# A change to a kernel

A Trainium2 kernel in raw Bass. Each change is traced through the code before it is run; then its result is given, and at the end why.

## The inputs

From the reference program:

~~~python
D_MODEL = 1024
BATCH = 1
SEQ = 512
DEPTH = 1
D_MIX = D_MODEL
D_LRU = D_MIX // 2
LRU_HEADS = 8
LRU_HEAD_DIM = D_LRU // LRU_HEADS
CONV_WIDTH = 4
LRU_C = 8.0
D_FOURIER = D_MIX - D_LRU
FOURIER_GROUPS = 4
FOURIER_GROUP_DIM = D_FOURIER // FOURIER_GROUPS
D_IN_PROJ = 2 * D_LRU + D_FOURIER
N_EXPERTS = 16
CAPACITY_FACTOR = 2
D_FF_EXPERT = 2 * D_MODEL
EPS = 1e-6
CHUNK = 64
LEFT_CHUNKS = 8
BAND_CHUNKS = LEFT_CHUNKS + 1
BAND = BAND_CHUNKS * CHUNK
N_HEADS = 8
HEAD_DIM = 64
ATTN_WIDTH = N_HEADS * HEAD_DIM
MAX_REL = 128
N_REL = CHUNK + MAX_REL
ATTN_SCALE = 1.0 / math.sqrt(HEAD_DIM)
NEG_INF = -1e30
SSM_WIDTH = 512
SSM_GROUP = 16
SSM_GROUPS = SSM_WIDTH // SSM_GROUP
SSM_STATE = 64
DT_MIN = 0.001
DT_MAX = 0.1
NORM_EPS = 1e-6
IN_COLS = 4 * ATTN_WIDTH + 2 * SSM_WIDTH + 2 * D_MODEL
SPLITS = list(np.cumsum([ATTN_WIDTH, ATTN_WIDTH, ATTN_WIDTH, ATTN_WIDTH, SSM_WIDTH, SSM_WIDTH, D_MODEL])[:])
_drawn_inputs = setup_inputs
def setup_inputs(seed=0):
    out = dict(first_inputs(seed))
    for name, value in second_inputs(seed + 1).items():
        if name != "x":
            out[name + "_2"] = value
    return out
def setup_inputs(seed=0):
    import zlib
    import numpy as np
    out = dict(_drawn_inputs(seed))
    spreads = {}
    factors = {'norm1_g': 3.136,
     'conv_b': 2.914,
     'lru_ba_f': 8.0,
     'lru_bx_f': 8.0,
     'lru_ba_b': 8.0,
     'lru_bx_b': 8.0,
     'norm2_g': 3.665,
     'normf_g': 2.712,
     'norm_gain_2': 8.0,
     'rel_bias_2': 8.0,
     'ssm_a_re_2': 64.0,
     'ssm_a_im_2': 64.0,
     'ssm_log_dt_2': 64.0,
     'ssm_b_re_2': 64.0,
     'ssm_b_im_2': 64.0,
     'ssm_c_re_2': 64.0,
     'ssm_c_im_2': 64.0,
     'b_glu_2': 53.947,
     'gate_bias_2': 40.359,
     'final_gain_2': 7.792}
    for name, (base, spread) in spreads.items():
        noise = np.random.default_rng([zlib.crc32(name.encode()), seed]).standard_normal(out[name].shape)
        drawn = base * np.exp(spread * noise) if base else spread * noise
        out[name] = __import__('jax').numpy.asarray(drawn.astype(out[name].dtype))
    for name, factor in factors.items():
        out[name] = (out[name] * factor).astype(out[name].dtype)
    return out
~~~

## The kernel

This version passes the check below. Parts that the changes do not touch are left out, as marked.

~~~python
from contextlib import ExitStack
import numpy as np
import concourse.bass as bass
from concourse import mybir
f32, f32r = mybir.dt.float32, mybir.dt.float32r
ALU = mybir.AluOpType
ACT = mybir.ActivationFunctionType
AX = mybir.AxisListType.X
P = 128
S = 512
D = 1024
TT = S // P
KT = D // P
LRU = D // 2
CT = LRU // P
CONV = 4
CONV_LEFT = CONV // 2
NE = 16
CAP = 2 * S // NE
FF = 2 * D
EPS = 1e-6
GELU_C = 0.7978845608028654
GELU_A = 0.044715
# ... lines 24 to 41 left out
UNIT = 2048
RING = 12
RING2 = 3
B1_UNITS = 12
WIDE = 2 * UNIT
# ... lines 47 to 54 left out
TINY = -float(np.finfo(np.float32).tiny)
# ... lines 56 to 59 left out
MOE_END = B1_UNITS + NE * E_UNITS
COLS = [("g1", KT), ("g2", KT), ("gb2", KT), ("conv_w", CONV * CT), ("conv_b", CT),
# ... lines 62 to 73 left out
class Jobs:
    def __init__(self, bank_full, unit_used):
        self.bank_full, self.unit_used = bank_full, unit_used
        self.uses, self.told, self.of, self.turn = [0] * 8, [0] * 8, {}, 0
    def add(self, name, bank=None, unit=None):
# ... lines 79 to 84 left out
        else:
            end = (self.unit_used, unit + 1)
        self.of[name] = (bank, self.uses[bank], end)
# ... lines 88 to 94 left out
def build(nc, x, cols_d, cst_d, wbd_d, w_in, dft_s, earlier_d, w_out, w_gate, w_up, w_down, gf_d, w_in2, relp,
          bc_d, w_glu, w_ao, w_so, w_out2, gfin_d, out, u_dram, y_dram, x_dram, l_dram):
    with ExitStack() as ctx:
        base = (nc.sbuf_base + 31) // 32 * 32
        ends = {}
        def area(name, off, *shape, parts=P, dtype=f32):
            n = int(np.prod(shape))
            assert off >= 0 and off + n <= SBUF, (name, off + n)
            ends[name] = off + -(-n // 8) * 8
            v = nc.alloc_sbuf_tensor_at(name, [P, n], dtype, offset=base + 4 * off)[0:parts, :]
            if len(shape) == 1:
                return v
            letters = "abcd"[:len(shape)]
            return v.rearrange(f"p ({' '.join(letters)}) -> p {' '.join(letters)}",
                               **dict(zip(letters[1:], shape[1:])))
# ... lines 110 to 115 left out
        wide = [area(f"wide{s}", s * WIDE, WIDE) for s in range(WIDE_RING)]
        xres = area("xres", RING * UNIT, TT, D)
        nrm = area("nrm", ends["xres"], TT, D)
        hT = area("hT", ends["nrm"], KT, S)
        hT_hi = area_r("hT_hi", ends["nrm"], KT, S)
        hT_lo = area_r("hT_lo", ends["xres"], KT, S)
        added, turned_rows = nrm, xres
        hT_lo2 = area_r("hT_lo2", RING * UNIT, KT, S)
        extra = area("extra", ends["xres"], WIDE)
        cols = area("cols", ends["hT"], NCOLS)
        cst = area("cst", ends["cols"], NCST)
        stat = area("stat", ends["cst"], 64)
        hbias = area("hbias", ends["stat"], 3 * KT)
        eps = stat[:, 63:64]
        slot_row = area("slot_row", ends["hbias"], 1, dtype=mybir.dt.uint32)
        Z = ends["slot_row"]
        ident, dft, slotrow = cst[:, 0:P], cst[:, P:3 * P], cst[:, 3 * P:3 * P + CAP]
        group_of = cst[:, 3 * P + CAP:NCST]
# ... lines 134 to 147 stand in the diff
        hi_b1 = [ring_r[9], ring_r[5], ring_r[11], area_r("hi_out", ends["nrm"] + CT * S, UNIT)]
        mix_hi = [hT_hi[:, g, :] for g in range(CT)] + [area_r(f"mix_hi{g}", 3 * UNIT + g * S, S) for g in range(CT)]
        mix_lo = area_r("mix_lo", Z, 2 * CT, S)
        hi_dft = area_r("hi_dft", ends["gt"], NDFT)
        fold = area("fold", ends["hi_dft"], CT, HALF)
        sin_part = area("sin_part", ends["hi_dft"], CT, HB)
        swapped = area("swapped", max(ends["fold"], ends["sin_part"]), S)
        gate_bias = area("gate_bias", ends["swapped"], 4 * CT)
        kpos = area("kpos", ends["gate_bias"], 2 * CT)
        kneg = area("kneg", ends["kpos"], 2 * CT)
        four_hi = area_r("four_hi", 0, 2, 2, CT, P)
        four_lo = area_r("four_lo", ends["four_hi"], 2, 2, CT, P)
        mid_hi = area_r("mid_hi", ends["four_lo"], CT, P)
        mid_lo = area_r("mid_lo", ends["mid_hi"], CT, P)
        aff = area("aff", Z, TT, NE + 2)
        posT = area("posT", ends["aff"], TT, NE + 2)
        sel = area("sel", ends["posT"], TT, CAP)
        gsel = area("gsel", ends["sel"], TT, 2, CAP)
# ... lines 166 to 180 left out
        lent = area("lent", ends["xinT"], WIDE)
        assert ends["lent"] == ends["eo"]
        first_rows = area("first_rows", ends["gsel"], 512)
        early = [area(f"early{EARLY - 1}", ends["nrm"], WIDE)]
        early += [last_early, area("early0", ends["eo"], WIDE)]
# ... lines 186 to 196 left out
        att_a = area("att_a", ends["xres"], 10 * P)
# ... lines 198 to 203 left out
        pT = area("pT", Z, 10 * P)
        gfin = area("gfin", Z, D)
# ... lines 206 to 251 left out
        unit_used = sem("unit_used")
# ... lines 253 to 262 left out
        square_sum, root_mean, normed = sem("square_sum"), sem("root_mean"), sem("normed")
# ... lines 264 to 266 left out
        swap_in, decay_ready, gate_squared = sem("swap_in"), sem("decay_ready"), sem("gate_squared")
        conv_ready, acts_ready, m2_ready, root_ready, lru_done = (
            sem("conv_ready"), sem("acts_ready"), sem("m2_ready"), sem("root_ready"), sem("lru_done"))
        gelu_in, gelu_tanh, gt_free = sem("gelu_in"), sem("gelu_tanh"), sem("gt_free")
        soft_in, soft_out, aff_ready, pos_ready = (
            sem("soft_in"), sem("soft_out"), sem("aff_ready"), sem("pos_ready"))
        earlier_in, sel_ready, gsel_ready, tanh_ready, act_ready = (
            sem("earlier_in"), sem("sel_ready"), sem("gsel_ready"), sem("tanh_ready"), sem("act_ready"))
# ... lines 275 to 295 left out
        jobs = Jobs(bank_full, unit_used)
        for k in range(KT):
            jobs.add(f"xT{k}", k)
        order_b1 = [("in", 0), ("in", 1), ("in", 2), ("in", 3), ("lru", 0), ("in", 4), ("in", 5), ("lru", 1), ("in", 6),
                    ("in", 7), ("lru", 2), ("in", 8)] + [("four", c) for c in range(2)] + [("mid", 0)] + [
            ("in", 9), ("in", 10), ("lru", 3)] + [("mix", g) for g in range(CT)] + [("in", 11)]
# ... lines 302 to 304 left out
        for what, n in order_b1:
# ... lines 306 to 310 left out
            elif what == "lru":
                for i in range(4):
                    jobs.add(f"lru{n}_{i}", unit=W_LRU if (n, i) == (CT - 1, 3) else None)
# ... lines 314 to 318 left out
        for o in range(8):
            jobs.add(f"out{o}", unit=B1_UNITS - 1 if o == 7 else None)
# ... lines 321 to 403 left out
        last_of = {s: B1_UNITS + max(n for n in range(E_UNITS, NE * E_UNITS) if place(n) % MOE_RING == i)
                   for i, s in enumerate(FIRST)}
        loads_b1 = [sum(slot_of(u) == s for u in range(B1_UNITS)) for s in range(RING)]
# ... lines 407 to 415 left out
        split_units = [*in_units[:5], W_DFT, in_units[5], *range(8, B1_UNITS), *range(M, M + 30)]
        split_tiles = [f"{n}{k}" for n, w in (("xT", KT), ("four", 2), ("mix", CT), ("lru", CT), ("yT", KT), ("za", CT), ("y", CT),
# ... lines 418 to 427 left out
        def high_stands(eng, tile):
            eng.wait_ge(hi_ready, split_tiles.index(tile) + 1)
        def both_stand(eng, tile):
            if tile in jobs.of:
                was_read(eng, tile)
            else:
                eng.wait_ge(lo_ready, in_sbuf.index(tile) + 1)
# ... lines 435 to 450 left out
        def _(sp):
            def load(unit, src, inner):
                s = slot_of(unit)
                if unit >= MOE_END:
# ... lines 455 to 457 left out
                    sp.wait_ge(unit_used, last + 1)
                    if v == SLOT8_BACK:
                        sp.wait_ge(*jobs.end(f"pv{PAIRS - 1}"))
                sp.dma_start(view(unit, inner), src).then_inc(ring_full[s], 16)
            for t in range(TT):
                sp.dma_start(xres[:, t, :], x[t * P:(t + 1) * P, :]).then_inc(x_in[t], 16)
            w_in_k = w_in.rearrange("(k p) n -> p k n", p=P)
            top_rows, rest_rows = slice(0, KT // 2), slice(KT // 2, KT)
            sp.dma_start(view(0, 256)[:, top_rows, :], w_in_k[:, top_rows, 0:256]).then_inc(ring_full[0], 16)
            sp.dma_start(view(0, 256)[:, rest_rows, :], w_in_k[:, rest_rows, 0:256]).then_inc(rest_in, 16)
# ... lines 468 to 472 left out
            sp.dma_start(ring[W_DFT][:, 0:NDFT], dft_s).then_inc(ring_full[W_DFT], 16)
            w_out_m = w_out.rearrange("(m p) n -> p m n", p=P)
            load(8, w_out_m[:, 4:6, :], D)
            sp.wait_ge(unit_used, 5)
            load(9, w_out_m[:, 6:8, :], D)
            load(10, w_out_m[:, 0:2, :], D)
            def load_halves(e, m, dst, arrived, i):
# ... lines 480 to 485 left out
                sp.wait_ge(half_used[i], 1)
                sp.dma_start(dst[:, 0:UNIT], src[:, 0:UNIT]).then_inc(half_full[i], 16)
                sp.wait_ge(unit_used, B1_UNITS + i + 1)
                sp.dma_start(dst[:, UNIT:WIDE], src[:, UNIT:WIDE]).then_inc(arrived, 16)
            def load_expert(e, m, dst, arrived, parts=False):
                if m < KT:
                    w, j = (w_gate, w_up)[m % 2], m // 2
                    src = w[bass.ds(e, 1), 2 * j * P:(2 * j + 2) * P, :].rearrange("a (p i) n -> p (a i n)", i=2)
                else:
                    j = m - KT
                    src = w_down[bass.ds(e, 1), 4 * j * P:(4 * j + 4) * P, :].rearrange("a (p i) n -> p (a i n)", i=4)
                    if parts and j == 2:
                        sp.dma_start(dst[:, 0:2 * D], src[:, 0:2 * D]).then_inc(down_rows[2], 16)
                        dst, src = dst[:, 2 * D:], src[:, 2 * D:]
                    elif parts:
                        sp.dma_start(dst[:, 0:2 * D], src[:, 0:2 * D]).then_inc(down_rows[0], 16)
                        sp.dma_start(dst[:, 2 * D:3 * D], src[:, 2 * D:3 * D]).then_inc(down_rows[1], 16)
                        dst, src = dst[:, 3 * D:], src[:, 3 * D:]
                sp.dma_start(dst, src).then_inc(arrived, 16)
            def load_first(n):
                q = place(n)
                load_expert(0, n, moe_ring[q], moe_full[q])
            sp.wait_ge(unit_used, 7)
            load_first(0)
            sp.wait_ge(unit_used, 8)
# ... lines 511 to 518 stand in the diff
            load_first(2)
            sp.wait_ge(unit_used, 10)
            load_first(3)
            load_first(4)
            sp.wait_ge(unit_used, 11)
            load_first(6)
            sp.wait_ge(unit_used, B1_UNITS)
            load_first(7)
            sp.wait_ge(*jobs.end("logitT"))
            load_first(9)
            sp.wait_ge(*jobs.end("logits"))
            load_expert(0, LENT, lent, lent_full)
            load_halves(0, E_UNITS - 1, moe_ring[0], moe_full[0], 0)
            def load_turn(i, first=False, final=False):
                for r in range(TURN):
                    for m in range(E_UNITS):
                        n = (r + 1) * E_UNITS + m
                        q = place(n)
                        if first and q == MOE_RING + 1:
                            load_halves(r + 1, m, moe_ring[1], moe_full[1], 1)
                            continue
                        if first:
                            sp.wait_ge(unit_used, B1_UNITS + before_in_ring[q - MOE_RING] + 1)
                        else:
                            sp.wait_ge(unit_used, i * (TURN * E_UNITS) + (B1_UNITS + n - MOE_RING + 1))
# ... lines 544 to 546 left out
            with sp.Fori(1, NE // TURN - 1) as i:
# ... lines 548 to 551 left out
            for u, c in enumerate(order):
# ... lines 553 to 557 left out
                if u == RING2 - 1:
                    for t in range(TT):
                        sp.wait_ge(between, t + 1)
                        sp.dma_start(x_dram[t * P:(t + 1) * P, :], added[:, t, :]).then_inc(x_saved, 16)
            sp.wait_ge(x_saved, 16 * TT)
            sp.wait_ge(slot_x2_out, 16)
            sp.wait_ge(*jobs.end(f"pv{PAIRS - 1}"))
            sp.dma_start(added, x_dram.rearrange("(t p) n -> p t n", p=P)).then_inc(x_back, 16)
# ... lines 566 to 568 left out
            for i in range(4):
                load(MOE_END + 26 + i, w_out2.rearrange("(m p) n -> p m n", p=P)[:, 2 * i:2 * i + 2, :], D)
            for o in range(2 * TT):
                t, h = o // 2, slice(o % 2 * 512, o % 2 * 512 + 512)
                sp.wait_ge(final_ready, o + 1)
                sp.dma_start(out[t * P:(t + 1) * P, h], added[:, t, h]).then_inc(stored, 16)
            sp.wait_ge(stored, 16 * 2 * TT)
        @block.tensor
        def _(pe):
# ... lines 578 to 602 left out
            def project(name, w, c0, rows, kn, tiles=None):
                if tiles is None:
                    b = start(name)
                for k in range(kn):
                    if tiles is not None:
                        both_stand(pe, f"{tiles}{k}")
# ... lines 609 to 613 left out
            def top_first(unit, names, tiles, low, order):
# ... lines 615 to 617 left out
                for k, ns in [(one, (0,)), (two, (0,)), (one, (1,)), (two, (1,))] + [(k, (0, 1)) for k in order[2:]]:
                    high_stands(pe, f"{tiles}{k}")
# ... lines 620 to 632 left out
                for n, name in enumerate(names):
                    for k in order:
                        both_stand(pe, f"{tiles}{k}")
# ... lines 636 to 638 left out
            def turned(t):
                for h in range(2):
                    b = start(f"xb{t}_{h}")
                    for q in range(4):
                        k = 4 * h + q
                        last = pe.transpose(b[:, q * P:(q + 1) * P], xres[:, t, k * P:(k + 1) * P], ident)
# ... lines 645 to 657 left out
            def out_project(prefix, rows, unit0, ms, rows_ready, router=False):
                for u, m0 in enumerate(ms):
                    unit = unit0 + u
                    for m in range(m0, m0 + 2):
                        both_stand(pe, rows_ready(m))
                    split(unit)
                    w = both(unit, D)
# ... lines 665 to 675 left out
                    if not tail:
                        last.then_inc(unit_used, 1)
            pe.wait_ge(cst_in, 16)
            transposes("xT", 0, nrm)
            for what, n in order_b1:
# ... lines 681 to 688 left out
                elif what == "four":
                    if n == 0:
                        pe.wait_ge(folded, 2)
                    for part in range(2):
                        b = start(f"four{n}_{part}")
                        rows = (fold, mixT[:, CT:2 * CT, 0:HALF])[part]
# ... lines 695 to 698 left out
                elif what == "mid":
                    b = start("mid")
                    for g in range(CT):
                        last = pe.matmul(b[0:1, g * P:(g + 1) * P], mixT[:, CT + g, HALF:HB], dft[:, 0:P],
                                         start=True, stop=True)
                    finish("mid", last)
                elif what == "lru":
# ... lines 706 to 710 left out
                    for d in range(2):
                        one, two = start(f"lru{n}_{2 * d}"), start(f"lru{n}_{2 * d + 1}")
                        for a in range(2):
                            here, there = slice(64 * a, 64 * a + 64), slice(64 - 64 * a, 128 - 64 * a)
                            first = pe.matmul(one[here, :], wbd[here, 8 * d + n, here], conv[here, n, :],
# ... lines 716 to 718 left out
                        finish(f"lru{n}_{2 * d}", first)
                        finish(f"lru{n}_{2 * d + 1}", second)
                else:
                    if n == 0:
                        split(W_DFT)
                        for c in range(2):
                            for part in range(2):
                                both_stand(pe, f"four{c}_{part}")
                        both_stand(pe, "mid")
# ... lines 728 to 739 left out
            out_project("out", lambda m: (mix_hi[m], mix_lo[:, m, :]), 8, (4, 6, 0, 2),
                        lambda m: f"mix{m - CT}" if m >= CT else f"lru{m}", router=True)
# ... lines 742 to 764 left out
            def gather(rows=xres, b=0):
# ... lines 766 to 783 left out
            def expert(e, turn, r, final=False):
# ... lines 785 to 806 left out
                for m in range(KT):
# ... lines 808 to 818 left out
                    last.then_inc(unit_used, 1)
# ... lines 820 to 852 left out
                for j in range(4):
# ... lines 854 to 874 left out
                    last.then_inc(unit_used, 1)
# ... lines 876 to 910 left out
            for part in range(2):
                b = start(f"rows{part}")
                for t in range(TT):
                    for q in range(2):
                        last = pe.matmul(b[CAP * q:CAP * q + CAP, 0:half], sel[:, t, :],
                                         xres[:, t, 512 * q + half * part:512 * q + half * part + half],
# ... lines 917 to 939 left out
            for u in range(2):
# ... lines 941 to 950 left out
                if u == 0:
                    last.then_inc(unit_used, 1)
# ... lines 953 to 1058 left out
        def _(act_e):
            steps = [0]
            def link(ins):
                steps[0] += 1
                ins.then_inc(act_step, 1)
                act_e.wait_ge(act_step, steps[0])
            act_e.dma_start(cst, cst_d).then_inc(cst_in, 16)
            act_e.dma_start(cols, cols_d).then_inc(cols_in, 16)
            def deviations():
                act_e.wait_ge(eps_set, 1)
                act_e.activation(stat[:, 61:62], eps, ACT.Sqrt)
                for t in range(TT):
                    act_e.wait_ge(x_in[t], 16)
                    act_e.activation(nrm[:, t, :], xres[:, t, :], ACT.Square, scale=D ** -0.5,
                                     accum_out=stat[:, t:t + 1]).then_inc(square_sum, 1)
                    act_e.wait_ge(square_sum, t + 1)
                    act_e.activation(stat[:, 4 + t:5 + t], stat[:, t:t + 1], ACT.Sqrt, bias=eps).then_inc(deviation, 1)
            def scaled_hi(prefix, gain, order=range(KT)):
                for k in order:
                    full(act_e, f"{prefix}{k}")
                    tile_hi(hT_hi[:, k, :], bank[k][:, :], scale=col(gain, k))
# ... lines 1080 to 1082 left out
            def weights_hi(unit):
                loaded(act_e, unit)
                if unit == 9:
                    act_e.wait_ge(unit_used, 6)
                elif unit == 10:
                    act_e.wait_ge(unit_used, 8)
                elif unit == 11:
                    act_e.wait_ge(unit_used, 8)
                elif unit in in_units[2:]:
                    act_e.wait_ge(unit_used, in_units[in_units.index(unit) - 2] + 1)
                elif unit in (M, M + 1):
                    s = B2_HI[unit - M]
                    act_e.wait_ge(unit_used, last_of[s // 2] + 1)
                elif unit > M:
                    act_e.wait_ge(unit_used, unit - 1)
# ... lines 1098 to 1107 left out
            link(act_e.activation(kneg, kneg, ACT.Exp, scale=-1.0))
            act_e.activation(kneg, kneg, ACT.Ln, bias=1.0).then_inc(lam_ln, 1)
            act_e.wait_ge(pad_zero, 1)
            def project_out(n):
                copy_out(f"in{n}", lrux[:, n, CONV_LEFT:CONV_LEFT + S] if n < CT else mixT[:, n if n < 8 else n - 8, :])
            def gates(c):
                if c == 0:
                    act_e.wait_ge(k_ready, 1)
                for d in range(2):
                    tile = gt[:, d, :, :]
                    if c:
                        act_e.wait_ge(gt_free, c)
                    for j in range(2):
                        name = f"lru{c}_{2 * d + j}"
                        full(act_e, name)
                        read(name, act_e.activation(tile[:, j, :], bank[jobs.bank(name)][:, :], ACT.Tanh, scale=0.5,
                                                    bias=gate_bias[:, (2 * d + j) * CT + c:(2 * d + j) * CT + c + 1]))
                    was_read(act_e, f"lru{c}_{2 * d}")
                    k = CT * d + c
                    act_e.activation(tile[:, 2, :], tile[:, 0, :], ACT.Exp, scale=kpos[:, k:k + 1],
                                     bias=kpos[:, k:k + 1])
                    act_e.activation(tile[:, 3, :], tile[:, 0, :], ACT.Tanh, scale=kneg[:, k:k + 1],
                                     bias=kneg[:, k:k + 1]).then_inc(decay_ready, 1)
                    act_e.wait_ge(decay_ready, 2 * c + d + 1)
                    act_e.activation(tile[:, 0, :], tile[:, 2, :], ACT.Square).then_inc(acts_ready, 1)
            def roots_of(c):
                for d in range(2):
                    act_e.wait_ge(m2_ready, 2 * c + d + 1)
                    act_e.activation(gt[:, d, 3, :], gt[:, d, 3, :], ACT.Sqrt).then_inc(root_ready, 1)
            def sine_out(g):
                copy_out(f"sin{g}", sin_part[:, g, :], bank[jobs.bank(f"sin{g}")][:, 0:HB])
            def mix_out(g):
                was_read(act_e, f"cos{g}")
# ... lines 1141 to 1152 stand in the diff
            project_out(2)
            project_out(3)
            weights_hi(3)
            gates(0)
            roots_of(0)
            project_out(4)
            project_out(5)
            weights_hi(4)
            gates(1)
            project_out(6)
            project_out(7)
            roots_of(1)
            weights_hi(W_DFT)
            weights_hi(7)
            gates(2)
            gate_out(0)
            for c in range(2):
                for part in range(2):
# ... lines 1171 to 1182 left out
            mix_out(0)
            mix_out(1)
            roots_of(3)
            mix_out(2)
            mix_out(3)
            weights_hi(9)
            gate_out(3)
            for c in range(CT):
                gelu_tanhs(c)
            weights_hi(10)
            for c in range(CT):
                act_e.wait_ge(lru_done, c + 1)
                tile_hi(mix_hi[c], mixT[:, c, :])
            weights_hi(11)
            for t in range(TT):
                def turned_out(hs):
                    for h in hs:
                        name = f"xb{t}_{h}"
# ... lines 1201 to 1218 stand in the diff
            copy_out("scoreT", score, bank[jobs.bank("scoreT")][0:NE, :])
            half = CAP * 4
            for part in range(2):
                copy_out(f"rows{part}", first_rows[:, half * part:half * part + half],
                         bank[jobs.bank(f"rows{part}")][:, 0:half])
            full(act_e, "posT")
            read("posT", act_e.activation(posT[:, :, 0:NE], bank[jobs.bank("posT")][:, 0:TT * NE].rearrange("p (t e) -> p t e", t=TT),
                                          ACT.Copy))
            def expert(e, final=False):
                def filled(b, n):
                    act_e.wait_ge(bank_full[b], e * EF[b] + (moe_told[b] + n + 1))
                if final:
                    for t in range(TT):
                        b = SCATTER[2 * t + 1]
                        act_e.wait_ge(bank_read[b], e * EU[b] + moe_uses[b])
                        if t:
                            act_e.wait_ge(x_sums, t)
                        act_e.activation(flat(act), added[:, t, :], ACT.Square, scale=D ** -0.5,
# ... lines 1237 to 1240 left out
                        act_e.activation(flat(actT), turned_rows[:, t, :], ACT.Square, scale=D ** -0.5,
                                         accum_out=stat[:, 32 + t:33 + t]).then_inc(gained_sums, 1)
                act_e.wait_ge(unit_used, e * E_UNITS + (B1_UNITS + KT - 1))
                for b in range(2):
                    act_e.activation(th[:, b, :], bank[1 + b][:, :], ACT.Tanh, scale=0.5).then_inc(tanh_ready, 1)
# ... lines 1246 to 1254 left out
                if not final:
                    act_e.wait_ge(unit_used, e * E_UNITS + (B1_UNITS + E_UNITS))
# ... lines 1257 to 1261 left out
            act_e.activation(flat(xinT), bank[7][:, :], ACT.Square, scale=D ** -0.5,
                             accum_out=stat[:, 44:45]).then_inc(slot_sums, 1)
            loaded(act_e, M)
            act_e.wait_ge(unit_used, last_of[B2_HI[0] // 2] + 1)
            act_e.activation(hi_of(M)[:, 0:UNIT // 2], ring[slot_of(M)][:, 0:UNIT // 2], ACT.Copy)
            act_e.wait_ge(slot_root, 1)
            act_e.activation(slot_hi, th[:, 0, :], ACT.Copy, scale=stat[:, 50:51]).then_inc(slot_high, 1)
# ... lines 1269 to 1275 left out
            act_e.activation(prep[:, 4, :], prep[:, 1, :], ACT.Exp, scale=float(T8)).then_inc(prep_exp, 1)
            act_e.wait_ge(sin_arg, 1)
            act_e.activation(prep[:, 7, :], prep[:, 5, :], ACT.Sin, scale=0.5).then_inc(prep_sin, 1)
# ... lines 1279 to 1299 left out
            for i in range(STEPS):
                weights_hi(M + 9 + i)
                if i % 2 == 0 and i < HEADS:
# ... lines 1303 to 1307 left out
                    for a in range(2):
                        act_e.wait_ge(shares_ready, i + a + 1)
                        for q in range(TT):
                            last = act_e.activation(att_tile(a, q), att_tile(a, q), ACT.Copy, scale=one_over(a)[:, q:q + 1])
                        last.then_inc(prob_ready, 1)
                for n in range(2):
# ... lines 1314 to 1316 left out
                    if g < 2 * CT:
# ... lines 1318 to 1320 left out
                        act_e.activation(dst, src, ACT.Tanh, scale=0.5).then_inc(th_ready, 1)
                    else:
# ... lines 1323 to 1326 left out
                        read(name, act_e.activation(dst, src, ACT.Tanh, scale=0.5, bias=hbias[:, KT + j:KT + 1 + j]))
# ... lines 1328 to 1345 left out
                if i in (GELU_STEP, GELU_STEP + 1):
                    cs = range(2 * (i - GELU_STEP), 2 * (i - GELU_STEP) + 2)
                    for c in cs:
                        act_e.wait_ge(ygelu_in, c + 1)
                        act_e.activation(tmp[:, c % 2, :], tmp[:, c % 2, :], ACT.Tanh, scale=GELU_C).then_inc(ytanh, 1)
# ... lines 1351 to 1355 left out
            for n in range(CT):
# ... lines 1357 to 1360 left out
                read(name, act_e.activation(ysT[:, n, :], bank[jobs.bank(name)][:, :], ACT.Tanh, scale=0.25,
# ... lines 1362 to 1374 left out
            for o in range(2 * TT):
                was_read(act_e, f"fin{o}")
                h = slice(o % 2 * 512, o % 2 * 512 + 512)
                act_e.activation(turned_rows[:, o // 2, h], added[:, o // 2, h], ACT.Square, scale=D ** -0.5,
                                 accum_out=stat[:, 40 + o:41 + o]).then_inc(square_sum, 1)
                if o % 2:
                    t = o // 2
                    act_e.wait_ge(half_sum, t + 1)
                    act_e.wait_ge(square_sum, 2 * TT + o + 1)
# ... lines 1384 to 1386 left out
        def _(pool):
            steps = [0]
            def link(ins):
                steps[0] += 1
                ins.then_inc(pool_step, 1)
                pool.wait_ge(pool_step, steps[0])
            def roots(n0, count0):
                for t in range(TT):
                    pool.wait_ge(square_sum, count0 + t + 1)
                    c = stat[:, n0 + t:n0 + t + 1]
                    link(pool.tensor_scalar(c, c, 1.0 / D, EPS, ALU.mult, ALU.add))
                    pool.tensor_tensor(stat[:, n0 + 4 + t:n0 + 5 + t], c, stat[:, 62:63], ALU.pow).then_inc(root_mean, 1)
            pool.memset(eps, EPS).then_inc(eps_set, 1)
            pool.memset(lrux, 0.0).then_inc(pad_zero, 1)
            link(pool.memset(stat[:, 62:63], -0.5))
            def swap(c):
                pool.wait_ge(conv_ready, c + 1)
                if c:
                    full(pool, f"lru{c - 1}_3")
                for a in range(2):
# ... lines 1407 to 1412 stand in the diff
            for t in range(TT):
                c, g = stat[:, 28 + t:29 + t], stat[:, 36 + t:37 + t]
                pool.wait_ge(x_sums, t + 1)
                link(pool.tensor_scalar(c, stat[:, 24 + t:25 + t], 1.0, EPS, ALU.mult, ALU.add))
                link(pool.tensor_scalar(g, c, EPS, 0.0, ALU.mult, ALU.add))
                pool.wait_ge(gained_sums, t + 1)
                link(pool.tensor_tensor(g, g, stat[:, 32 + t:33 + t], ALU.add))
                pool.tensor_tensor(g, g, stat[:, 62:63], ALU.pow).then_inc(root_mean, 1)
            for t in range(TT):
                c = stat[:, 28 + t:29 + t]
                pool.tensor_tensor(c, c, stat[:, 62:63], ALU.pow).then_inc(x_root, 1)
            pool.wait_ge(bank_full[0], moe_told[0] + LAST * EF[0])
            for n in range(2):
                pool.dma_start(gf_half[64 * n:64 * n + 64, :], gf_d[512 * n:512 * n + 512].partition_broadcast(64)
                               ).then_inc(gf_half_in, 16)
            pool.wait_ge(bank_read[6], jobs.before("yT6"))
            pool.tensor_tensor(stat[:, 50:51], stat[:, 49:50], stat[:, 62:63], ALU.pow).then_inc(slot_root, 1)
            pool.tensor_tensor(stat[:, 51:52], stat[:, 48:49], stat[:, 62:63], ALU.pow).then_inc(slot_root, 1)
# ... lines 1431 to 1494 left out
            for t in range(TT):
                c = stat[:, 48 + t:49 + t]
                pool.wait_ge(square_sum, 2 * TT + 2 * t + 1)
                pool.tensor_scalar(c, stat[:, 40 + 2 * t:41 + 2 * t], 1.0, EPS, ALU.mult, ALU.add).then_inc(half_sum, 1)
        @block.vector
        def _(dve):
            steps = [0]
            def link(ins):
                steps[0] += 1
                ins.then_inc(dve_step, 1)
                dve.wait_ge(dve_step, steps[0])
            def tt(out_, a, b, op):
                return dve.tensor_tensor(out_, a, b, op)
            def stt(out_, a, s, b, op0, op1):
                return dve.scalar_tensor_tensor(out_, a, s, b, op0, op1)
            def normalise(n0, count0, dst, tiles=range(TT)):
                for t in tiles:
                    dve.wait_ge(root_mean, count0 + t + 1)
                    dve.tensor_scalar(dst[:, t, :], xres[:, t, :], stat[:, n0 + 4 + t:n0 + 5 + t], None,
# ... lines 1514 to 1518 left out
            def tile_lo(tile, dst, src, hi):
                high_stands(dve, tile)
                tt(dst, src, hi, ALU.subtract).then_inc(lo_ready, 1)
            def scaled_lo(prefix, gain, ks, low):
                for k in ks:
                    if prefix == "xT" and k >= 3 * KT // 4:
                        full(dve, f"{prefix}{KT - 1}")
                    high_stands(dve, f"{prefix}{k}")
                    read(f"{prefix}{k}", stt(low[:, k, :], bank[k][:, :], col(gain, k), hT_hi[:, k, :], ALU.mult,
                                             ALU.subtract))
            for t in range(TT):
                dve.wait_ge(deviation, t + 1)
                link(dve.reciprocal(stat[:, 4 + t:5 + t], stat[:, 4 + t:5 + t]))
                dve.tensor_scalar(nrm[:, t, :], xres[:, t, :], stat[:, 4 + t:5 + t], None, ALU.mult).then_inc(normed, 1)
# ... lines 1533 to 1551 left out
            def convolved(c):
                was_read(dve, f"in{c}")
                o = conv[:, c, :]
                link(dve.tensor_scalar(o, lrux[:, c, 0:S], col("conv_w", c), col("conv_b", c), ALU.mult, ALU.add))
                for k in range(1, CONV):
                    last = stt(o, lrux[:, c, k:k + S], col("conv_w", k * CT + c), o, ALU.mult, ALU.add)
                    if k < CONV - 1:
                        link(last)
                last.then_inc(conv_ready, 1)
            def recurrence_inputs(c):
                for d in range(2):
                    dve.wait_ge(acts_ready, 2 * c + d + 1)
                    stt(gt[:, d, 3, :], gt[:, d, 0, :], 1.0, gt[:, d, 3, :], ALU.add, ALU.mult).then_inc(m2_ready, 1)
                for d in range(2):
                    last = stt(gt[:, d, 1, :], gt[:, d, 1, :], 1.0, conv[:, c, :], ALU.add, ALU.mult)
                link(last)
            def recurrence_scans(c):
                for d in range(2):
                    dve.wait_ge(root_ready, 2 * c + d + 1)
                    link(stt(gt[:, d, 1, :], gt[:, d, 3, :], 0.5, gt[:, d, 1, :], ALU.mult, ALU.mult))
                    a, b, h = gt[:, d, 2, :], gt[:, d, 1, :], gt[:, d, 0, :]
                    if d:
                        a, b, h = a[:, ::-1], b[:, ::-1], h[:, ::-1]
                    link(dve.tensor_tensor_scan(h, a, b, 0.0, ALU.mult, ALU.add))
                tt(conv[:, c, :], gt[:, 0, 0, :], gt[:, 1, 0, :], ALU.add).then_inc(gt_free, 1)
            def folds():
                for g in range(CT):
                    was_read(dve, f"in{CT + g}")
                f = mixT[:, CT:2 * CT, :]
                dve.tensor_copy(fold[:, :, 0:1], f[:, :, 0:1])
                link(tt(fold[:, :, 1:HALF], f[:, :, 1:HALF], f[:, :, S - 1:HALF:-1], ALU.add))
                dve.memset(f[:, :, 0:1], 0.0).then_inc(folded, 1)
                tt(f[:, :, 1:HALF], f[:, :, 1:HALF], f[:, :, S - 1:HALF:-1], ALU.subtract).then_inc(folded, 1)
            def unfold(g):
                was_read(dve, f"sin{g}")
                full(dve, f"cos{g}")
                y, b = mixT[:, CT + g, :], bank[jobs.bank(f"cos{g}")]
                tt(y[:, 0:HB], b[:, 0:HB], sin_part[:, g, :], ALU.subtract)
                read(f"cos{g}", tt(y[:, S - 1:HALF:-1], b[:, 1:HALF], sin_part[:, g, 1:HALF], ALU.add))
            def mix_low(g):
# ... lines 1592 to 1603 stand in the diff
            weights_lo(2)
            convolved(2)
            weights_lo(3)
            recurrence_inputs(0)
            convolved(3)
            recurrence_scans(0)
            weights_lo(4)
            recurrence_inputs(1)
            folds()
            recurrence_scans(1)
            weights_lo(W_DFT)
            weights_lo(7)
            recurrence_inputs(2)
            for c in range(2):
                for part in range(2):
                    name = f"four{c}_{part}"
                    high_stands(dve, name)
                    read(name, tt(flat(four_lo[:, c, part, :, :]), bank[jobs.bank(name)][:, :],
                                  flat(four_hi[:, c, part, :, :]), ALU.subtract))
            high_stands(dve, "mid")
# ... lines 1624 to 1637 left out
            def lru_low(c):
                tile_lo(f"lru{c}", mix_lo[:, c, :], mixT[:, c, :], mix_hi[c])
# ... lines 1640 to 1643 left out
            lru_low(1)
            gated_lru(3)
            lru_low(2)
            lru_low(3)
            weights_lo(11)
            def residual(prefix, scale, os=range(8)):
                for o in os:
                    name = f"{prefix}{o}"
                    r = xres[:, o // 2, o % 2 * 512:o % 2 * 512 + 512]
                    full(dve, name)
                    read(name, stt(r, bank[jobs.bank(name)][:, :], scale, r, ALU.mult, ALU.add))
            def in_place(t):
                full(dve, f"xb{t}_1")
                normalise(8, 0, xres, range(t, t + 1))
            residual("out", 1.0, range(4))
            in_place(0)
            residual("out", 1.0, range(4, 6))
            in_place(1)
# ... lines 1662 to 1667 stand in the diff
            dve.tensor_copy(aff[:, :, NE:NE + 1], col("place", 0, TT).unsqueeze(2))
            dve.memset(posT[:, :, NE:NE + 2], 0.0)
            in_place(3)
            dve.reciprocal(stat[:, 0:4], stat[:, 12:16])
            full(dve, "logits")
            gates_of, width = aff[:, :, 0:NE], [P, TT, NE]
            read("logits", tt(gates_of, bank[jobs.bank("logits")][:, 0:P].rearrange("p (t e) -> p t e", t=TT)[:, :, 0:NE],
                              stat[:, 12:16].unsqueeze(2).to_broadcast(width), ALU.mult))
            was_read(dve, "logits")
            link(dve.tensor_reduce(stat[:, 16:20], gates_of, AX, ALU.max))
            tt(gates_of, gates_of, stat[:, 16:20].unsqueeze(2).to_broadcast(width), ALU.subtract).then_inc(soft_in, 1)
            dve.memset(ones, 1.0)
            dve.wait_ge(soft_out, 1)
            link(dve.tensor_reduce(stat[:, 20:24], gates_of, AX, ALU.add))
            link(dve.reciprocal(stat[:, 20:24], stat[:, 20:24]))
            tt(aff[:, :, 0:NE], aff[:, :, 0:NE], stat[:, 20:24].unsqueeze(2).to_broadcast([P, TT, NE]),
               ALU.mult).then_inc(aff_ready, 1)
            def select(e):
# ... lines 1686 to 1707 left out
            dve.wait_ge(earlier_in, 16)
            full(dve, "row0")
            for t in range(TT):
                last = dve.scalar_tensor_tensor(counted, bank[jobs.bank("row0")][:, :], aff[:, t, 0:1],
                                                earlier[:, (TT - 1 - t) * P:(TT - 1 - t) * P + S], ALU.subtract, ALU.is_gt,
# ... lines 1713 to 1733 left out
            def slot_products(e, factor=0.5):
                for b in range(2):
                    dve.wait_ge(tanh_ready, 2 * e + (b + 1))
                    stt(th[:, b, :], th[:, b, :], 1.0, bank[1 + b][:, :], ALU.add, ALU.mult).then_inc(bank_read[1 + b], 1)
                dve.wait_ge(unit_used, e * E_UNITS + (B1_UNITS + KT))
                for b in range(2):
                    dve.wait_ge(bank_read[1 + b], e * EU[1 + b] + (moe_uses[1 + b] + 1))
                    stt(act[:, b, :], th[:, b, :], factor, bank[3 + b][:, :], ALU.mult, ALU.mult).then_inc(act_ready, 1)
            def expert(e, plain=False, first=False):
# ... lines 1743 to 1757 left out
                for o, b in enumerate(SCATTER):
# ... lines 1759 to 1761 left out
                    if first:
                        stt(r, xres[:, o // 2, cs], stat[:, o // 2:o // 2 + 1], bank[b][:, :], ALU.mult,
# ... lines 1764 to 1783 left out
            for t in range(TT):
                dve.wait_ge(x_root, t + 1)
                stt(added[:, t, :], added[:, t, :], stat[:, 28 + t:29 + t], gfb, ALU.mult, ALU.mult).then_inc(between, 1)
# ... lines 1787 to 1796 left out
            dve.wait_ge(unit_used, MOE_END)
            tt(th[:, 0, :], bank[7][:, :], gf_half, ALU.mult).then_inc(slot_gained, 1)
            dve.wait_ge(slot_gained, 1)
            dve.scalar_tensor_tensor(th[:, 1, :], th[:, 0, :], 1.0 / D, th[:, 0, :], ALU.mult, ALU.mult,
# ... lines 1801 to 1803 left out
            stt(stat[:, 49:50], stat[:, 48:49], EPS, bank[6][:, 1:2], ALU.mult, ALU.add).then_inc(bank_read[6], 1)
            dve.wait_ge(slot_high, 1)
            dve.wait_ge(slot_gained, 1)
            stt(slot_lo, th[:, 0, :], stat[:, 50:51], slot_hi, ALU.mult, ALU.subtract).then_inc(slot_low, 1)
# ... lines 1808 to 1834 left out
            link(stt(p(8), p(5), -PI_HI, p(2), ALU.mult, ALU.add))
            link(stt(p(8), p(5), -PI_MID, p(8), ALU.mult, ALU.add))
            link(stt(p(5), p(5), -PI_LO, p(8), ALU.mult, ALU.add))
# ... lines 1838 to 1953 left out
            def lag_rows(c):
# ... lines 1955 to 1959 left out
                stt(lagsb[:, T8 - 1, :], diag, col("skip", c), b[:, 0:SG], ALU.mult, ALU.add)
# ... lines 1961 to 1967 left out
            def gelu_end(c):
                dve.wait_ge(ytanh, c + 1)
                stt(yT[:, c, :], tmp[:, c % 2, :], 1.0, yT[:, c, :], ALU.add, ALU.mult).then_inc(y_ready, 1)
                dve.wait_ge(y_ready, c + 1)
            def scores_out(p, a):
                h = 2 * p + a
                for q in range(TT):
# ... lines 1975 to 1982 left out
                    moved = stt(dst[:, nk - near:nk], src[:, nk - near:nk], SCALE,
# ... lines 1984 to 1993 left out
            for i in range(STEPS):
                if i % 2 == 0 and 0 < i <= HEADS:
# ... lines 1996 to 1999 left out
                    read(name, stt(z, bank[jobs.bank(name)][:, :], 0.5, z, ALU.mult, ALU.mult))
# ... lines 2001 to 2011 left out
                for n in range(2):
                    g = 2 * i + n
                    if g < 2 * CT:
# ... lines 2015 to 2017 left out
                        read(name, stt(dst, dst, 1.0, bank[jobs.bank(name)][:, :], ALU.add, ALU.mult))
# ... lines 2019 to 2024 left out
                if i in (GELU_STEP, GELU_STEP + 1):
                    cs = range(2 * (i - GELU_STEP), 2 * (i - GELU_STEP) + 2)
                    for c in cs:
# ... lines 2028 to 2030 left out
                        link(dve.tensor_scalar(s, s, GELU_A, 1.0, ALU.mult, ALU.add))
# ... lines 2032 to 2036 left out
            def attention_out(d):
# ... lines 2038 to 2040 left out
                read(name, stt(gaT[:, d, :], gaT[:, d, :], 1.0, bank[jobs.bank(name)][:, :], ALU.add, ALU.mult))
# ... lines 2042 to 2046 left out
            for c in range(CT):
# ... lines 2048 to 2053 left out
                link(stt(tmp[:, 1, :], ysT[:, c, :], 1.0, tmp[:, 0, :], ALU.add, ALU.mult))
                stt(ysT[:, c, :].rearrange("p (j t) -> p t j", t=T8), tmp[:, 1, :].rearrange("p (t j) -> p t j", t=T8),
# ... lines 2056 to 2063 left out
            for d in range(KT):
# ... lines 2065 to 2069 left out
                read(name, stt(gsT[:, d, :], gsT[:, d, :], 1.0, bank[jobs.bank(name)][:, :], ALU.add, ALU.mult))
# ... lines 2071 to 2079 left out
            def finished(t, hs=(0, 1)):
# ... lines 2081 to 2083 left out
                for h in hs:
                    r = added[:, t, 512 * h:512 * h + 512]
                    stt(r, r, stat[:, 52 + t:53 + t], gfin[:, 512 * h:512 * h + 512], ALU.mult,
                        ALU.mult).then_inc(final_ready, 1)
            def merged_row(o):
                r = added[:, o // 2, o % 2 * 512:o % 2 * 512 + 512]
                full(dve, f"fin{o}")
                read(f"fin{o}", stt(r, bank[jobs.bank(f"fin{o}")][:, :], 0.5, r, ALU.mult, ALU.add))
# ... lines 2092 to 2098 left out
def lay_out(i):
# ... lines 2100 to 2140 left out
    earlier = np.where(np.arange(S + (TT - 1) * P) <= (TT - 1) * P + np.arange(P)[:, None], TINY, 0.0).astype(np.float32)
    return {
        "x": f["x"][0], "cols": cols, "cst": cst, "wbd": bd.reshape(P, -1), "w_in": f["w_in"], "dft_s": dft_s, "earlier": earlier,
# ... lines 2144 to 2149 left out
def kernel(**inputs):
# ... lines 2151 to 2158 left out
    args.append(nc.dram_tensor("out", (S, D), f32, kind="ExternalOutput").ap())
    args.append(nc.dram_tensor("u_scratch", (LRU, T8, NCH), f32, kind="Internal").ap())
    args.append(nc.dram_tensor("y_scratch", (LRU, T8, NCH), f32, kind="Internal").ap())
    args.append(nc.dram_tensor("x_scratch", (S, D), f32, kind="Internal").ap())
# ... lines 2163 to 2165 left out
    return r.results[0]["out"].reshape(1, S, D)
~~~

## The check

Each version is built for the chip and then run in the instruction-level simulator with its race detector on. The run must end, and the outputs must be finite and agree with the reference within bounds. A version can fail by a data race, a semaphore race, a deadlock, NaN or inf, wrong values, a read of memory that it has not written, or a refusal by the build. The simulator fills memory that was never written with NaN and refuses most reads of bytes that still belong to an earlier tile.

## Change 1, to the kernel above

~~~diff
--- before.py
+++ after.py
@@ -134,14 +134,17 @@
         def col(name, i=0, n=1):
             return cols[:, COL[name] + i:COL[name] + i + n]
         mixT = area("mixT", Z, 2 * CT, S)
-        lrux = area("lrux", ends["mixT"], CT, S + CONV)
-        conv = area("conv", ends["lrux"], CT, S)
-        gt = area("gt", ends["conv"], 2, 4, S)
+        conv = area("conv", ends["mixT"], CT, S)
+        lrux = area("lrux", ends["conv"], CT, S + CONV)
+        gelu_s = area("gelu_s", ends["conv"], CT, S)
+        gt = area("gt", ends["lrux"], 2, 4, S)
+        turned_both = area("turned_both", ends["mixT"], KT, S)
         xT = [area("xT_a", ends["mixT"], KT // 2, S), area("xT_b", ends["mixT"] + KT // 2 * S, KT // 2, S)]
         ring.append(area("ring12", ends["xT_b"], UNIT))
         ring_r.append(area_r("ring12_r", ends["xT_b"], UNIT))
         last_early = area("early1", ends["ring12"], WIDE)
-        squares = area("squares", ends["early1"], D)
+        last_squares = area("last_squares", Z + 5 * S, KT, P)
+        squares = [turned_both[:, :, (TT - 1) * P:]] * (TT - 1) + [last_squares]
         earlier = area("earlier", ends["early1"], S + (TT - 1) * P)
         top = area("top", ends["earlier"], 8, parts=NE)
         gfb = area("gfb", ends["early1"], D)
@@ -511,8 +514,6 @@
             load_first(1)
             load_expert(0, EXTRA, extra, extra_full)
             sp.wait_ge(gt_free, CT)
-            high_stands(sp, f"lru{CT - 1}")
-            both_stand(sp, f"lru{CT - 1}")
             load(11, w_out_m[:, 2:4, :], D)
             load_first(8)
             sp.wait_ge(unit_used, 9)
@@ -1141,12 +1142,12 @@
                 tile_hi(mix_hi[CT + g], mixT[:, CT + g, :])
             def gelu_tanhs(c):
                 act_e.wait_ge(gelu_in, c + 1)
-                act_e.activation(lrux[:, c, 0:S], lrux[:, c, 0:S], ACT.Tanh, scale=GELU_C * GELU_A).then_inc(gelu_tanh, 1)
+                act_e.activation(gelu_s[:, c, :], gelu_s[:, c, :], ACT.Tanh, scale=GELU_C * GELU_A).then_inc(gelu_tanh, 1)
             def gate_out(c):
                 project_out(8 + c)
                 was_read(act_e, f"in{8 + c}")
                 act_e.wait_ge(conv_ready, c + 1)
-                act_e.activation(lrux[:, c, 0:S], mixT[:, c, :], ACT.Square).then_inc(gate_squared, 1)
+                act_e.activation(gelu_s[:, c, :], mixT[:, c, :], ACT.Square).then_inc(gate_squared, 1)
             project_out(0)
             project_out(1)
             weights_hi(2)
@@ -1201,18 +1202,17 @@
                         copy_out(name, xT[h][:, :, t * P:(t + 1) * P],
                                  bank[jobs.bank(name)][:, :].rearrange("p (k c) -> p k c", c=P))
                 was_read(act_e, f"out{2 * t + 1}")
+                if t:
+                    act_e.wait_ge(square_sum, TT + t)
                 if t == TT - 1:
                     turned_out((0,))
-                if t:
-                    act_e.wait_ge(square_sum, TT + t)
+                    act_e.wait_ge(unit_used, B1_UNITS)
                 else:
                     act_e.wait_ge(lru_done, CT)
-                act_e.activation(squares, xres[:, t, :], ACT.Square,
+                act_e.activation(squares[t], xres[:, t, :].rearrange("p (k c) -> p k c", c=P), ACT.Square,
                                  accum_out=stat[:, 8 + t:9 + t]).then_inc(square_sum, 1)
                 if t < TT - 1:
                     turned_out((0, 1))
-            act_e.wait_ge(square_sum, 2 * TT)
-            act_e.dma_start(earlier, earlier_d).then_inc(earlier_in, 16)
             copy_out("logitT", logT, bank[jobs.bank("logitT")][:, 0:P])
             act_e.wait_ge(soft_in, 1)
             act_e.activation(aff[:, :, 0:NE], aff[:, :, 0:NE], ACT.Exp).then_inc(soft_out, 1)
@@ -1407,6 +1407,8 @@
                     pool.dma_start(swapped[64 - 64 * a:128 - 64 * a, :], conv[64 * a:64 * a + 64, c, :]).then_inc(swap_in, 16)
             for c in range(CT):
                 swap(c)
+            pool.wait_ge(lru_done, CT)
+            pool.dma_start(earlier, earlier_d).then_inc(earlier_in, 16)
             roots(8, TT)
             pool.wait_ge(unit_used, B1_UNITS + WIDE_RING + EARLY)
             pool.dma_start(gfb, gf_d.partition_broadcast(P)).then_inc(gf_in, 16)
@@ -1592,12 +1594,12 @@
                 tile_lo(f"mix{g}", mix_lo[:, CT + g, :], mixT[:, CT + g, :], mix_hi[CT + g])
             def gated_lru(c):
                 dve.wait_ge(gelu_tanh, c + 1)
-                link(stt(mixT[:, c, :], lrux[:, c, 0:S], 1.0, mixT[:, c, :], ALU.add, ALU.mult))
+                link(stt(mixT[:, c, :], gelu_s[:, c, :], 1.0, mixT[:, c, :], ALU.add, ALU.mult))
                 stt(mixT[:, c, :], mixT[:, c, :], 0.5, conv[:, c, :], ALU.mult, ALU.mult).then_inc(lru_done, 1)
             def gelu_cubes():
                 for c in range(CT):
                     dve.wait_ge(gate_squared, c + 1)
-                    g = lrux[:, c, 0:S]
+                    g = gelu_s[:, c, :]
                     stt(g, g, 1.0 / GELU_A, mixT[:, c, :], ALU.add, ALU.mult).then_inc(gelu_in, 1)
             convolved(0)
             convolved(1)
@@ -1662,6 +1664,7 @@
             residual("out", 1.0, range(6, 8))
             name = f"xb{TT - 1}_1"
             full(dve, name)
+            dve.wait_ge(square_sum, 2 * TT - 1)
             read(name, dve.tensor_copy(xT[1][:, :, (TT - 1) * P:TT * P],
                                        bank[jobs.bank(name)][:, :].rearrange("p (k c) -> p k c", c=P)))
             in_place(2)
~~~

### Trace

1. The diff, hunk by hunk.
- Areas: `conv` and `lrux` swap places. `gelu_s` is a new view at the start of `lrux`. `turned_both` spans `xT_a` and `xT_b`. `squares` becomes a list of strided views plus `last_squares` at `Z + 5 * S`.
- SP: the two waits on `lru3` before `load(11, …)` go away.
- ACT: the gelu square and tanh use `gelu_s`.
- ACT: the second-norm squares go to `squares[t]`, the `square_sum` wait moves above `turned_out((0,))`, `unit_used >= 12` is awaited at t=3, and the final `square_sum` wait and the `earlier` DMA go away.
- Pool: waits `lru_done >= 4`, then issues the `earlier` DMA.
- DVE: `gated_lru` and `gelu_cubes` use `gelu_s`.
- DVE: a wait `square_sum >= 7` comes before the copy into `xT[1]`.

2. Offsets in fp32 words from Z. `mixT` (and `mix_lo`, also at Z) is 0..4096. `conv` is 4096..6144. `lrux` is 6144..8208, since 4*516 = 2064. `gelu_s` is 6144..8192. `gt` is 8208..12304, as before. `xT_a` is 4096..6144 and `xT_b` is 6144..8192, so `turned_both` is 4096..8192. `ring12` is 8192..10240, `early1` 10240..14336, `earlier` 14336..15232. Total space does not grow: the old `squares` tail to 15360 is still spanned by `gfb`.

3. Can `gelu_s[:, c, :]` overwrite `lrux` data that a convolution still needs? Tile c is 512c..512c+512 and `lrux[c]` is 516c..516c+516, both relative to 6144. Tile 0 lies in `lrux[0]`. Tile 2 is 1024..1536, touching `lrux[1]` (516..1032) and `lrux[2]` (1032..1548). Tile 3 is 1536..2048, touching `lrux[2]` and `lrux[3]`. No tile reaches `lrux[c+1]`. `act_e.wait_ge(conv_ready, c + 1)` holds the Square until convolution c, and those before it on the same queue, are finished. The writers `project_out(0)` to `project_out(3)` precede every `gate_out`, and those convolutions waited for them. Closed.

4. Who writes `gelu_s` before it is read? The Square writes it and increments `gate_squared`. `gelu_cubes` waits for that and increments `gelu_in`. The Tanh waits for that and increments `gelu_tanh`, and `gated_lru` waits for that. All four use the same name and the same 512 columns. Closed.

5. Is `load(11, …)` safe without the `lru3` waits? The slot expression is not printed; the `gt_free` wait points to `ring12`. Formerly `conv` ended at 8208, so `conv[:, 3, 496:512]` lay inside `ring12` until `gated_lru(3)` read it, which explains a wait that late. Now those 16 words are the tail of `lrux[3]`, columns 500..515. Their last reader is `convolved(3)`, since `gelu_s` stops at 8192. `convolved(3)` precedes the last `recurrence_scans`, whose final add, `.then_inc(gt_free, 1)`, gives `gt_free` = 4. That add also ends the use of `gt`. Closed for `ring12`.

6. The removed waits also stood before `load_first(8)`. The expression `place(8)` is left out. Could that destination be `early1`, which also covers the head of `hi_dft` (from 12304), read by the `mix` matmuls? If so, that DMA must follow those reads. ACT has `roots_of(3)` after `mix_out(1)`, so the last scans come after the cosine of g=1 is read. Whether they also follow g=2 and g=3 depends on left-out DVE lines before `def lru_low`. No printed line shows an overlap in time. This stays a residual risk, not a finding.

7. First squares: `squares[0..2]` is `turned_both[:, :, 384:512]`, shape [128, 8, 128]. This covers columns 384..511 of each `conv` and `gelu_s` tile. At t=0 ACT waits `lru_done >= 4`. `gated_lru(3)` reads `conv[:, 3, :]` in the instruction with that increment, and `gelu_s` in the linked one before it. Pool's reads of `conv` for `swapped` ended before the lru matmuls. Closed.

8. Do the squares meet the turned copies in the same area? For t=0..2 `turned_out` writes columns 0..383, disjoint from 384..511. At t=1 and t=2 the waits `square_sum >= 5` and `>= 6` order successive scratch writes. At t=3 ACT waits 7 before `turned_out((0,))` writes `xT[0]` columns 384..511. DVE writes the same columns of `xT[1]` after its own `dve.wait_ge(square_sum, 2 * TT - 1)`, also 7. The eighth square goes elsewhere, so the true transposed values are not overwritten. Closed.

9. Could that DVE wait make a cycle? Increment 7 is ACT's Square at t=2, which needs `out5` read by `residual("out", 1.0, range(4, 6))`, already earlier on DVE. It does not need `in_place(2)` or `in_place(3)`, which come afterwards. No cycle. Pool's new wait precedes `roots(8, TT)`, which needs `square_sum` 5, itself after `lru_done` 4. `unit_used >= 12` is the end of `out7`, whose reading ACT already awaited. No cycle there either.

10. `last_squares` is 2560..3584, `mix_lo` tiles 5 and 6. Their readers are the out matmuls, and `unit_used >= 12` puts all of them before the write. `aff`, `posT`, `sel`, `gsel` and `first_rows` end at 72, 144, 400, 912 and 1424, below it. `lent` might cover it, but its DMA waits for `logits`, which depends on `logT`, copied by ACT after the eighth Square. The Trainium skill's PSUM page states that the ScalarE queue is strict FIFO. The kernel itself takes a later ACT increment as covering earlier work: `decay_ready` sits on the Tanh after the Exp whose output is read. The exact place of `logT` is left out.

11. New `earlier` DMA on Pool: 14336..15232 aliases part of the `sin_part`, `swapped`, `gate_bias`, `kpos` and `kneg` region. `sin_part` was read by `unfold`; ACT's `mix_out(3)` awaits those reads and precedes `gelu_tanhs`, on which `lru_done` depends. `swapped` was read by the lru matmuls, and the biases by `gates(3)`, all upstream of the scans. Only one DMA increments `earlier_in`, to 16, and DVE still waits for 16. The old scratch that shared these bytes is gone, so dropping the ACT wait of 8 exposes nothing there. Pool's `roots` still awaits each sum.

12. Operands: input `xres[:, t, :]` becomes [128, 8, 128] and matches the output shape. All are fp32 in SBUF, with the partition in dim 0. ACT accepts multi-dimensional patterns elsewhere in this kernel.

13. Weighing: no printed line yields a fault. The riskiest new access is the scratch in columns 384..511 of the turned rows, closed by `square_sum >= 7` on both ACT and DVE. The remaining doubt is the unseen destination of `load_first(8)` after the removed waits; if that failed it would be a data race. The forecast is a pass.

Verdict before the run: it passes the check (chance of passing: 74 in 100).

### Result

The version passed the check. It also gave the right result on a Trainium2 chip.

## Why change 1 passed

A near version failed with a data race:

~~~text
RaceCondition: Single-core race (core 0)
WRITE(ring12_98) without proper synchronization with prior op WRITE(lrux_93) which is DVE instruction #112, but this WRITE is only synchronized with DVE instructions through #108. The current op is SDMA packets on HWDGE queue of SP (qSPDynamicHW) engines 0,1,2,3,4,5,6,7,8,9,10,11,12,13,14,15 (#19 on engine 0).
[cut]
~~~

From that version to this one:

~~~diff
--- before.py
+++ after.py
@@ -137,4 +137,5 @@
         conv = area("conv", ends["mixT"], CT, S)
         lrux = area("lrux", ends["conv"], CT, S + CONV)
+        gelu_s = area("gelu_s", ends["conv"], CT, S)
         gt = area("gt", ends["lrux"], 2, 4, S)
         turned_both = area("turned_both", ends["mixT"], KT, S)
@@ -143,5 +144,5 @@
         ring_r.append(area_r("ring12_r", ends["xT_b"], UNIT))
         last_early = area("early1", ends["ring12"], WIDE)
-        last_squares = area("last_squares", Z + 2 * WIDE // 4, KT, P)
+        last_squares = area("last_squares", Z + 5 * S, KT, P)
         squares = [turned_both[:, :, (TT - 1) * P:]] * (TT - 1) + [last_squares]
         earlier = area("earlier", ends["early1"], S + (TT - 1) * P)
@@ -1142,10 +1143,10 @@
             def gelu_tanhs(c):
                 act_e.wait_ge(gelu_in, c + 1)
-                act_e.activation(lrux[:, c, 0:S], lrux[:, c, 0:S], ACT.Tanh, scale=GELU_C * GELU_A).then_inc(gelu_tanh, 1)
+                act_e.activation(gelu_s[:, c, :], gelu_s[:, c, :], ACT.Tanh, scale=GELU_C * GELU_A).then_inc(gelu_tanh, 1)
             def gate_out(c):
                 project_out(8 + c)
                 was_read(act_e, f"in{8 + c}")
                 act_e.wait_ge(conv_ready, c + 1)
-                act_e.activation(lrux[:, c, 0:S], mixT[:, c, :], ACT.Square).then_inc(gate_squared, 1)
+                act_e.activation(gelu_s[:, c, :], mixT[:, c, :], ACT.Square).then_inc(gate_squared, 1)
             project_out(0)
             project_out(1)
@@ -1594,10 +1595,10 @@
             def gated_lru(c):
                 dve.wait_ge(gelu_tanh, c + 1)
-                link(stt(mixT[:, c, :], lrux[:, c, 0:S], 1.0, mixT[:, c, :], ALU.add, ALU.mult))
+                link(stt(mixT[:, c, :], gelu_s[:, c, :], 1.0, mixT[:, c, :], ALU.add, ALU.mult))
                 stt(mixT[:, c, :], mixT[:, c, :], 0.5, conv[:, c, :], ALU.mult, ALU.mult).then_inc(lru_done, 1)
             def gelu_cubes():
                 for c in range(CT):
                     dve.wait_ge(gate_squared, c + 1)
-                    g = lrux[:, c, 0:S]
+                    g = gelu_s[:, c, :]
                     stt(g, g, 1.0 / GELU_A, mixT[:, c, :], ALU.add, ALU.mult).then_inc(gelu_in, 1)
             convolved(0)
~~~

The place most easily broken is the boundary at Z + 8192, where `ring12` starts. In this version `lrux` fills 6144 to 8208, so `lrux[:, 3, 500:516]` lies in `ring12`, and `load(11, …)` now follows `gt_free` at 4 without the two `lru3` waits.

`gelu_s = area("gelu_s", ends["conv"], CT, S)` keeps it right. Packed at 512 words a tile, it ends at 8192, so the gelu square, cube, tanh and product never touch the loaded bytes. The last printed reader of the 16 shared words is `convolved(3)`, which DVE issues before the last scans.

The near version ran the gelu steps on `lrux[:, c, 0:S]`. For c=3 that is 7692 to 8204, with 12 words inside `ring12`. The message names an unsynchronized `WRITE(ring12_98)` after `WRITE(lrux_93)` by DVE #112, covered only through #108. Among the lines that differ, the only DVE write to `lrux` is the in-place cube in `gelu_cubes`, and only its c=3 tile reaches `ring12`, so that is the write named. `gt_free`'s last add is likely #108; the intervening lines are left out. The other line that differs moves `last_squares` from Z + 2048 to Z + 2560, and neither place touches `lrux` or `ring12`.

The deciding rule is the message's: the DMA write must be ordered after the DVE write to shared bytes. In the earlier kernel `lrux` ended at 6160, below `ring12`. The 16 shared words were the tail of `conv`, guarded by `both_stand(sp, f"lru{CT - 1}")`.

The trace in hindsight. Steps 3 and 5 decided it: `gelu_s` "stops at 8192", and the 16 shared words are "columns 500..515" of `lrux[3]`. Recounted, 6144 + 3 × 516 = 7692 and 7692 + 500 = 8192.

Step 6 left the destination of `load_first(8)` open because `place` is not printed; the simulator reported no race there. Step 5's slot for unit 11 was inferred, and the near message naming `ring12` supports it. Step 10 left the place of `logT` open, and step 11's aliases depend on the unprinted size of `hi_dft`; the pass shows no reported conflict in either, and the chip gave the right result.

When buffers are reordered and waits before a DMA are dropped, compute the end of every view still read or written after the remaining wait, padded rows included: here a row pitch of 516 instead of 512 carried the last gelu tile 12 words into the DMA's destination.
